# A change to a kernel

A Trainium2 kernel in raw Bass. Each change is traced through the code before it is run; then its result is given, and at the end why.

## The inputs

From the reference program:

~~~python
D_MODEL = 1024
BATCH = 1
SEQ = 512
DEPTH = 2
DEC_BATCH = 1
DEC_SEQ = 32
PAST_LEN = 128
CHUNK = 64
N_EVEN = (DEPTH + 1) // 2
N_ODD = DEPTH // 2
EPS = 1e-6
NEG_INF = -1e30
A_WIDTH = D_MODEL // 2
A_CONV = 3
B_HEADS = 8
B_KV_HEADS = 2
B_HEAD_DIM = 64
IDX_HEADS = 8
IDX_DIM = 32
TOPK_MAX = 256
Q_BLOCK = 128
REL_BUCKETS = 32
REL_MAX_DIST = 128
RNN_WIDTH = D_MODEL
RNN_BLOCKS = 8
RNN_BLOCK = RNN_WIDTH // RNN_BLOCKS
C_CONV = 4
RG_C = 8.0
MEM_LEN = 256
X_HEADS = 4
X_HEAD_DIM = D_MODEL // X_HEADS
D_FF = 2816
F_CONV = 3
EVEN_SIZES = (A_WIDTH, A_WIDTH, A_WIDTH, B_HEADS * B_HEAD_DIM, B_KV_HEADS * B_HEAD_DIM,
              B_KV_HEADS * B_HEAD_DIM, IDX_HEADS * IDX_DIM, IDX_DIM, IDX_HEADS)
EVEN_IN = 3 * A_WIDTH + B_HEADS * B_HEAD_DIM + 2 * B_KV_HEADS * B_HEAD_DIM + IDX_HEADS * IDX_DIM + IDX_DIM + IDX_HEADS
EVEN_OUT = A_WIDTH + B_HEADS * B_HEAD_DIM
kernel_name = "hybrid_streaming_conv_dsa_rglru_step"
~~~

The reference program's inputs, by name, type and shape:

~~~text
x_prompt: float32 [1, 512, 1024]
x_sample: float32 [1, 32, 1024]
cache_b_k: float32 [1, 1, 128, 2, 64]
cache_b_v: float32 [1, 1, 128, 2, 64]
cache_b_kidx: float32 [1, 1, 128, 32]
state_a_conv: float32 [1, 1, 2, 512]
state_c_conv: float32 [1, 1, 3, 1024]
state_c_h: float32 [1, 1, 1024]
state_ffn_conv: float32 [2, 1, 2, 2816]
cache_mem_k: float32 [2, 1, 256, 4, 256]
cache_mem_v: float32 [2, 1, 256, 4, 256]
mem_prompt: float32 [1, 256, 1024]
rel_table: float32 [32, 8]
g_mix: float32 [2, 1024]
w_in_even: float32 [1, 1024, 2600]
a_conv_w: float32 [1, 3, 512]
b_q_norm: float32 [1, 64]
b_k_norm: float32 [1, 64]
w_out_even: float32 [1, 1024, 1024]
w_in_odd: float32 [1, 1024, 2048]
c_conv_w: float32 [1, 4, 1024]
c_conv_b: float32 [1, 1024]
c_w_a: float32 [1, 8, 128, 128]
c_b_a: float32 [1, 1024]
c_w_i: float32 [1, 8, 128, 128]
c_b_i: float32 [1, 1024]
c_lambda: float32 [1, 1024]
w_out_odd: float32 [1, 1024, 1024]
g_mem: float32 [2, 1024]
g_x: float32 [2, 1024]
w_xq: float32 [2, 1024, 1024]
w_xk: float32 [2, 1024, 1024]
w_xv: float32 [2, 1024, 1024]
x_q_norm: float32 [2, 256]
x_k_norm: float32 [2, 256]
w_xo: float32 [2, 1024, 1024]
g_ffn: float32 [2, 1024]
w_up: float32 [2, 1024, 5632]
f_conv_w: float32 [2, 3, 2816]
f_conv_b: float32 [2, 2816]
w_down: float32 [2, 2816, 1024]
~~~

## The kernel

This version passes the check below. Parts that the changes do not touch are left out, as marked.

~~~python
import math
from contextlib import ExitStack
import numpy as np
import concourse.bass as bass
from concourse import mybir
P = 128
PROMPT, GAP, SAMPLE = 512, 4, 32
SS = PROMPT + GAP
T = SS + SAMPLE
H = T // 2
D, KT = 1024, 8
PAST = 128
DEPTH = 2
HEADS, HD, IDX_HEADS, IDX_DIM = 8, 64, 8, 32
XHEADS, MEM = 4, 256
FF_T, HALF_T = 22, 11
KEYS = PROMPT + PAST + SAMPLE
EPS = 1e-6
NEG = -1e30
TAKEN = -3e38
CHUNK_MAX = HALF_T * P
F32 = mybir.dt.float32
F32R = mybir.dt.float32r
BF16 = mybir.dt.bfloat16
ALU = mybir.AluOpType
ACT = mybir.ActivationFunctionType
AXX = mybir.AxisListType.X
PAR_FIELDS = [("g_mix", 16), ("g_x", 16), ("g_ffn", 16), ("g_mem", 16), ("xq", 4), ("xk", 4), ("bq", 1),
              ("bk", 1), ("a_w", 12), ("c_w", 32), ("c_b", 8), ("ba", 8), ("bi", 8), ("lam", 8),
              ("f_w", 132), ("f_b", 44), ("a_hist", 16), ("c_hist", 32), ("f_hist", 176), ("h0", 8), ("eps", 1)]
PAR = {}
# ... lines 32 to 35 left out
PAR_COLS = _at
A_TILES = 4
EVEN_HEAD = 9
PHASES = [("in_even", EVEN_HEAD + 5 * A_TILES, 1024), ("mv0", 8, 1024), ("out_even", 8, 1024),
# ... lines 40 to 44 left out
C0, T0, COLS = {}, {}, []
# ... lines 46 to 51 left out
N_CHUNKS, N_EVICTS = _c, _t
MK_AT = [[("in_even", EVEN_HEAD + 5 * (_m // 2) + 1 + 2 * (_m % 2)) for _m in range(8)], [("gate", 2 * _m) for _m in range(8)]]
MKC = [[C0[_p] + _i for _p, _i in _row] for _row in MK_AT]
MKT = [[T0[_p] + _i for _p, _i in _row] for _row in MK_AT]
DVE_LO = range(C0["mv0"] + 2, C0["mv0"] + 8)
QTILES = [(128 * j, 128, 0, 128 * (j + 1), 0 if j == 0 else 16) for j in range(4)] + [(SS, SAMPLE, PROMPT, PAST + SAMPLE, 5)]
TOPK_TILES = [1, 2, 3, 4]
SC_OFF = {1: 0, 2: 256, 3: 640, 4: 1152}
MB_OFF = {0: 0, 1: 128, 2: 384, 3: 768, 4: 1280}
BIAS_OFF = {0: 384, 1: 256, 2: 128, 3: 0, 4: 256}
IDX_STEPS = [(j, h) for j in TOPK_TILES for h in range(IDX_HEADS)]
TOPK_ROUNDS = [(j, r) for j in TOPK_TILES for r in range(QTILES[j][4])]
UNITS = [(j, n, t) for j in range(5) for t in range(4) for n in range(2)]
PAIRS = len(UNITS) // 2
STD_USES = [("n", 0), ("m", 0)] + [("h", u) for u in range(9)] + [("n", 1)] + [("h", u) for u in range(9, 13)] + [
    ("n", 2), ("n", 3)] + [("h", u) for u in range(13, 17)] + [("n", 4)] + [("h", u) for u in range(17, 21)] + [("n", 5)]
HN0 = {"in_even": 0, "mk0": 5, "xq0": 9, "mk1": 13, "xq1": 17}
READS = {"in_even": 0, "xq0": 1, "up0a": 2, "in_odd": 3, "xq1": 4, "up1a": 5}
FEEDS = {"out_even": 1, "xo0": 2, "down0b": 3, "out_odd": 4, "xo1": 5}
XUNITS = [0, 1, 2, 4, 3]
HN_BEFORE = [0, 9, 13, 13, 17, 21]
GAIN = [("g_mix", 0), ("g_x", 0), ("g_ffn", 0), ("g_mix", 8), ("g_x", 8), ("g_ffn", 8)]
class Steps:
    def __init__(self):
        self.base, self.local = 0, 0
    def next(self):
        self.local += 1
        return self.base + self.local
    def enter(self, i, per_turn):
        self.saved, self.per_turn = self.base + self.local, per_turn
        self.base, self.local = self.saved + i * per_turn, 0
    def leave(self, turns):
        assert self.local == self.per_turn, (self.local, self.per_turn)
        self.base, self.local = self.saved + turns * self.per_turn, 0
def build(nc, a, o, scratch, bands):
    ctx = ExitStack()
    with ctx:
        def at(name, shape, dt, offset):
            return nc.alloc_sbuf_tensor_at(name, shape, dt, offset=offset)
        def size(shape, dt):
            n = 2 if dt == BF16 else 4
            for s in shape[1:]:
                n *= s
            return -(-n // 32) * 32
        def pack(start, limit, items):
            out = []
            for name, shape, dt in items:
                out.append(at(name, shape, dt, start))
                start += size(shape, dt)
            assert start <= limit, (items[0][0], start, limit)
            return out
        tile_b = size([P, T], F32)
        X_AT = 16512
        XHL_AT = X_AT + KT * T * 4
        HHL_AT = XHL_AT + 2 * KT * T * 4
        HALF_B = size([P, HALF_T, T], F32)
        W_AT = HHL_AT + 2 * HALF_B
        C_AT = W_AT + 6 * CHUNK_MAX * 4
        END = 229344
        X = at("X", [P, KT, T], F32, X_AT)
        XH, XL = pack(XHL_AT, HHL_AT, [("XH", [P, KT, T], F32R), ("XL", [P, KT, T], F32R)])
        HH, HL = pack(HHL_AT, W_AT, [("HH", [P, HALF_T, T], F32R), ("HL", [P, HALF_T, T], F32R)])
        HTAIL, LTAIL = HHL_AT + KT * T * 4, HHL_AT + HALF_B + KT * T * 4
        WRAW = pack(W_AT, C_AT, [("WRAW0", [P, CHUNK_MAX], F32), ("WRAW1", [P, CHUNK_MAX], F32)])
        WHI = pack(W_AT + 2 * CHUNK_MAX * 4, C_AT, [("WHI0", [P, CHUNK_MAX], F32R), ("WHI1", [P, CHUNK_MAX], F32R)])
        WLO = pack(W_AT + 4 * CHUNK_MAX * 4, C_AT, [("WLO0", [P, CHUNK_MAX], F32R), ("WLO1", [P, CHUNK_MAX], F32R)])
# ... lines 118 to 122 left out
        M_AT = C_AT + sum(size(s, d) for _, s, d in consts)
        RSTD, PR, CST, CSTB, RM, RMC, SP, NSP, SPT, HB, GQ, FST, AST, CSTATE, HST, STAT = pack(C_AT, M_AT, consts)
        IDENT, ONES_D, ONES_X, ONES_B = (CST[:, 128 * i:128 * i + 128] for i in range(4))
        S_AT = M_AT + 4 * 8192
        MK, MV, CK, CV = pack(M_AT, S_AT, [("MK", [P, 8, MEM], F32), ("MV", [P, 2, D], F32), ("CK", [P, 8, MEM], F32),
                                           ("CV", [P, 2, D], F32)])
        MRAW = at("MRAW", [P, 8, MEM], F32, M_AT)
        SQ, SQA, STD = pack(S_AT, END, [("SQ", [P, 2, T], F32), ("SQA", [P, T], F32), ("STD", [P, T], F32)])
        S2 = S_AT + size([P, 2, T], F32) + 2 * tile_b
        IQ, KI, WQ = pack(M_AT + 8192, M_AT + 2 * 8192, [("IQ", [P, 2, T], F32), ("KI", [P, KEYS], F32), ("WQ", [P, 5, 8], F32)])
# ... lines 133 to 135 left out
        EB = at("EB", [P, 8, 512], F32, M_AT + 2 * 8192)
        BT, OH, RT, MSQ = pack(M_AT + 2 * 8192, S_AT, [("BT", [8, 640], F32), ("OH", [32, 640], F32),
                                                       ("RT", [32, 8], F32), ("MSQ", [P, 8, MEM], F32)])
        LG = [at("LG0", [P, 3, 512], F32, HTAIL), at("LG1", [P, 3, 512], F32, LTAIL)]
        UB, CB = pack(HTAIL, HHL_AT + HALF_B, [("UB", [P, 552], F32), ("CB", [P, T], F32)])
        RL, YC = pack(LTAIL, W_AT, [("RL", [P, 2, 512], F32), ("YC", [P, T], F32)])
        KWB = at("KWB", [P, T], F32, HTAIL + 2208)
        PTS = at("PTS", [P, 2, 2, 4, 4, P], F32, XHL_AT)
        MH = [at("MH0", [P, 8, MEM], F32R, HHL_AT + A_TILES * T * 4), at("MH1", [P, 8, MEM], F32R, M_AT + 2 * 8192)]
        ML = [at("ML0", [P, 8, MEM], F32R, HHL_AT + HALF_B + A_TILES * T * 4), at("ML1", [P, 8, MEM], F32R, M_AT + 3 * 8192)]
        QX = at("QX", [P, 8, T], F32, S2)
        PX0, PX1 = at("PX0", [P, 4, MEM], F32, HTAIL), at("PX1", [P, 4, MEM], F32, LTAIL)
        PTX = at("PTX", [P, 2, 2, 512], F32, XHL_AT)
        GB, YB, GE, H32 = pack(S2, END, [("GB", [P, 552], F32), ("YB", [P, T], F32), ("GE", [P, T], F32),
                                         ("H32", [P, T], F32)])
        RB, RA, RCV = pack(S2, END, [("RB", [P, 8, T], F32), ("RA", [P, 2, T], F32), ("RCV", [P, 552], F32)])
        RG = at("RG", [P, 8, T], F32, HHL_AT)
        RM2, RU = pack(HTAIL, HHL_AT + HALF_B, [("RM2", [P, 2, T], F32), ("RU", [P, T], F32)])
        RIG = at("RIG", [P, 2, T], F32, LTAIL)
        XHf, HHf, MHf = XH[:].bitcast(F32), HH[:].bitcast(F32), [m[:].bitcast(F32) for m in MH]
        WHIf = [w[:].bitcast(F32) for w in WHI]
        PS = nc.alloc_psum_tensor("PS", [P, 2, 2, 512], F32)
        AX = nc.alloc_psum_tensor("AX", [P, 4, 512], F32)
        PSB = PS[:].rearrange("p s h n -> p (s h) n")
        def score_bank(s, h):
            return PS[:, s % 2, h, :] if s else AX[:, 2 + h, :]
        def sem(name):
            return ctx.enter_context(nc.semaphore(name))
        raw_landed = [sem("raw_landed0"), sem("raw_landed1")]
        hi_done, lo_done, chunk_done, evicted = sem("hi_done"), sem("lo_done"), sem("chunk_done"), sem("evicted")
        par_landed, cst_landed, bias_in_landed = sem("par_landed"), sem("cst_landed"), sem("bias_in_landed")
        x_landed = [sem(f"x_landed{i}") for i in range(KT // 2)]
        mem_landed, kv_landed, cache_landed, out_stored = sem("mem_landed"), sem("kv_landed"), sem("cache_landed"), sem("out_stored")
# ... lines 169 to 172 left out
        hn_sq, hn_sum, hn_mm, hn_std, hn_out = sem("hn_sq"), sem("hn_sum"), sem("hn_mm"), sem("hn_std"), sem("hn_out")
# ... lines 174 to 176 left out
        vt_mm, vt_ready, idx_mm, relu_done, idx_sum = sem("vt_mm"), sem("vt_ready"), sem("idx_mm"), sem("relu_done"), sem("idx_sum")
        mb_ready, yc_ready, yh_even, yl_even = sem("mb_ready"), sem("yc_ready"), sem("yh_even"), sem("yl_even")
        qk_done, lg_ready, exp_done, p_ready = sem("qk_done"), sem("lg_ready"), sem("exp_done"), sem("p_ready")
        pt_done, pt_read, pv_done = sem("pt_done"), sem("pt_read"), sem("pv_done")
        xs_done, xnm, xexp, xp, xt_done = sem("xs_done"), sem("xnm"), sem("xexp"), sem("xp"), sem("xt_done")
        xt_read, xpv_done, xyh, xyl = sem("xt_read"), sem("xpv_done"), sem("xyh"), sem("xyl")
        gb_ready, gconv0, gconv, gelu_done = sem("gb_ready"), sem("gconv0"), sem("gconv"), sem("gelu_done")
        hh_ready, hl_ready = sem("hh_ready"), sem("hl_ready")
        lam_a, lam_v, rz_ready, rconv0, rx_ready = sem("lam_a"), sem("lam_v"), sem("rz_ready"), sem("rconv0"), sem("rx_ready")
        gates_mm, rxh, rxl, gates_read, r_ready, ta_done = sem("gates_mm"), sem("rxh"), sem("rxl"), sem("gates_read"), sem("r_ready"), sem("ta_done")
        m2_ready, mult_ready, scanned, gelu2, ry = sem("m2_ready"), sem("mult_ready"), sem("scanned"), sem("gelu2"), sem("ry")
        ryh, ryl = sem("ryh"), sem("ryl")
        def par(name, i=0, n=1):
            if isinstance(i, int):
                return PR[:, PAR[name][0] + i:PAR[name][0] + i + n]
            return PR[:, bass.ds(i + PAR[name][0], n)]
        def logits(u):
            return LG[u % 6 // 3][:, u % 3, :]
        def halves(ap):
            return ap.rearrange("p (h n) -> p h n", h=2)
        LEN = {p[0]: p[1] for p in PHASES}
        def key_mean(u):
            return AX[:, 0, :] if u < HN0["mk1"] else PS[:, MKT[1][0] % 2, 1, :]
        block = ctx.enter_context(nc.Block())
        @block.sync
        def _(sp):
            def load(c, src, cols, parity):
                if not isinstance(c, int) or c >= 2:
                    sp.wait_ge(lo_done, c - 1)
                sp.dma_start(WRAW[parity][:, 0:cols], src).then_inc(raw_landed[parity], 16)
            def stream(ph, first=0, last=None):
                c0 = C0[ph] + first
                with sp.Fori(0, ((LEN[ph] if last is None else last) - first) // 2) as i:
                    for k in range(2):
                        src = a["w_" + ph][i * 2 + (first + k)] if ph != "gate" else (a["w_gx"], a["w_gate"])[k][i]
                        load(i * 2 + (c0 + k), src, COLS[c0 + k], (c0 + k) % 2)
            def store(dst, src):
                sp.dma_start(dst, src).then_inc(out_stored, 16)
                return 1
            sp.dma_start(PR[:], a["par"]).then_inc(par_landed, 16)
# ... lines 217 to 241 left out
            stream("in_even", EVEN_HEAD + 4)
            sp.wait_ge(hn_out, HN0["in_even"] + 5)
            n += store(o["bk"][:, 0:PROMPT], KTT[:, 0:PROMPT])
            n += store(o["bk"][:, PROMPT:PROMPT + SAMPLE], KTT[:, PROMPT + PAST:KEYS])
            n += store(o["bv"], VF[:])
            n += store(o["bki"][:, 0:PROMPT], KI[0:32, 0:PROMPT])
            n += store(o["bki"][:, PROMPT:PROMPT + SAMPLE], KI[0:32, PROMPT + PAST:KEYS])
            sp.wait_ge(out_stored, 16 * n)
            stream("mv0")
            sp.wait_ge(yc_ready, A_TILES)
            n += store(o["a_state"], AST[:])
            stream("out_even")
            for l in range(DEPTH):
                if l == 1:
                    sp.dma_start(MRAW[:], a["mem"]).then_inc(mem_landed, 16)
                    stream("in_odd")
                    stream("gate")
                    stream("mv1")
                    stream("out_odd")
                    n += store(o["c_state"], CSTATE[:])
                    n += store(o["h_last"], HST[:])
                stream(f"xq{l}")
                sp.wait_ge(*((yl_even, A_TILES + 5) if l == 0 else (chunk_done, C0["out_odd"])))
                sp.dma_start(CK[:], a["cache_mk"][l]).then_inc(cache_landed, 16)
                sp.dma_start(CV[:], a["cache_mv"][l]).then_inc(cache_landed, 16)
                sp.wait_ge(hn_out, HN0[f"mk{l}"] + 4)
                n += store(o["mem_k"][l], MK[:])
                sp.wait_ge(evicted, T0[f"mv{l}"] + 2)
                n += store(o["mem_v"][l], MV[:])
                stream(f"xo{l}")
                for half in "ab":
                    stream(f"up{l}{half}")
                    stream(f"down{l}{half}")
                sp.wait_ge(gb_ready, FF_T * (l + 1))
                n += store(o["f_state"][l], FST[:])
                sp.wait_ge(out_stored, 16 * n)
            for m in range(KT):
                sp.wait_ge(evicted, T0["down1b"] + m + 1)
                n += store(o["y"][:, m, :], X[:, m, :])
            sp.wait_ge(out_stored, 16 * n)
        @block.gpsimd
        def _(pool):
            def lo(c, cols, parity):
                pool.wait_ge(hi_done, c + 1)
                pool.tensor_tensor(WLO[parity][:, 0:cols], WRAW[parity][:, 0:cols], WHIf[parity][:, 0:cols],
                                   ALU.subtract).then_inc(lo_done, 1)
            def unused_columns(first, last):
                pool.memset(HHf[:, first:last, PROMPT:SS], 0.0).then_inc(pool_init, 1)
                pool.memset(HL[:].bitcast(F32)[:, first:last, PROMPT:SS], 0.0).then_inc(pool_init, 1)
# ... lines 291 to 312 left out
        def _(act):
            def hi(c, parity, cols, turn):
                act.wait_ge(raw_landed[parity], turn * 16 + 16)
                if not isinstance(c, int) or c >= 2:
                    act.wait_ge(chunk_done, c - 1)
                act.activation(WHI[parity][:, 0:cols], WRAW[parity][:, 0:cols], ACT.Copy).then_inc(hi_done, 1)
            def ahead(c):
                if c + 2 < N_CHUNKS:
                    hi(c + 2, c % 2, COLS[c + 2], (c + 2) // 2)
            def norm_tile(norm, m, k):
                g, g0 = GAIN[norm]
                if not isinstance(m, int) or 8 * norm + m >= 2:
                    act.wait_ge(sq_summed, m + (8 * norm - 1))
                act.activation(XH[:, m, :], X[:, m, :], ACT.Copy, scale=par(g, m + g0)).then_inc(xh_ready, 1)
                act.activation(SQ[:, k, :], X[:, m, :], ACT.Square).then_inc(sq_ready, 1)
            def std_free(use):
                at_ = STD_USES.index(use)
                if at_:
                    act.wait_ge(std_read, at_)
            def std(norm):
                act.wait_ge(ssq_done, norm + 1)
                std_free(("n", norm))
                act.activation(halves(STD[:]), AX[:, 0:2, 0:H], ACT.Sqrt, bias=par("eps")).then_inc(std_ready, 1)
            def head_square(u, src, ready):
                act.wait_ge(evicted, ready)
                if u:
                    act.wait_ge(hn_mm, u)
                dst = SQ[:, 0, :] if u < 5 else SQ[:, :, 0:MEM] if src.shape[-1] == MEM else SQ[:]
                act.activation(dst, src, ACT.Square).then_inc(hn_sq, 1)
            def head_std(u, memory):
                act.wait_ge(hn_mm, u + 1)
                std_free(("h", u))
                out, src = (STD[:, 0:MEM], key_mean(u)[:, 0:MEM]) if memory else (halves(STD[:]), AX[:, 0:2, 0:H])
                act.activation(out, src, ACT.Sqrt, bias=par("eps")).then_inc(hn_std, 1)
            def residual(ph):
                norm, c0, t0 = FEEDS.get(ph), C0[ph], T0[ph]
                def tile(m, k):
                    if norm is not None:
                        act.wait_ge(evicted, m + (t0 + 1))
                        norm_tile(norm, m, k)
# ... lines 353 to 360 left out
            def memory_high(l, m):
                if m == 0:
                    act.wait_ge(mem_landed, 16 * (l + 1))
                act.activation(MH[l][:, m, :], MRAW[:, m, :], ACT.Copy, scale=par("g_mem", 8 * l + m)).then_inc(mh_ready, 1)
            def key_square(l, hd):
                head_square(HN0[f"mk{l}"] + hd, MK[:, 2 * hd:2 * hd + 2, :], MKT[l][2 * hd + 1] + 1)
# ... lines 367 to 405 left out
            def conv_high(t):
                act.wait_ge(yc_ready, t + 1)
                act.activation(HH[:, t, :], YC[:], ACT.Copy).then_inc(yh_even, 1)
            for t in range(A_TILES):
                i = c0 + EVEN_HEAD + 5 * t
# ... lines 411 to 429 left out
            def evict_pt(u):
# ... lines 431 to 436 left out
                if j < 4:
                    src = AX[:, u % 2, 0:kb * P].rearrange("p (k q) -> p k q", q=P)
                    act.activation(PTS[:, j % 2, n, 0:kb, t, :], src, ACT.Copy).then_inc(pt_read, 1)
                else:
                    act.activation(PTS[:, j % 2, n, 0, t, 0:nq], AX[:, u % 2, 0:nq], ACT.Copy)
                    act.activation(PTS[0:32, j % 2, n, 1, t, 0:nq], AX[0:32, u % 2, P:P + nq], ACT.Copy).then_inc(pt_read, 1)
            def evict_o(j):
                q0, nq = QTILES[j][0:2]
                act.wait_ge(pv_done, j + 1)
                src = AX[:, 2 + j % 2, 0:512].rearrange("p (t q) -> p t q", t=4)[:, :, 0:nq]
                act.activation(HH[:, 4:8, q0:q0 + nq], src, ACT.Copy).then_inc(yh_even, 1)
            for p in range(PAIRS + 4):
                if p < PAIRS:
# ... lines 450 to 461 left out
            def cross(l):
# ... lines 463 to 466 left out
                def exponentials(s):
                    nq, px = (P if XUNITS[s] < 4 else SAMPLE), (PX0, PX1)[s % 2]
                    act.wait_ge(xnm, b + s + 1)
                    if s >= 2:
                        act.wait_ge(xt_done, b + s - 1)
                    for i in range(4):
                        act.activation(px[0:nq, i, :], score_bank(s, i // 2)[0:nq, 256 * (i % 2):256 * (i % 2) + 256],
                                       ACT.Exp, scale=1.0 / 16, bias=STAT[0:nq, 2, 4 * s + i:4 * s + i + 1],
                                       accum_out=STAT[0:nq, 3, 4 * s + i:4 * s + i + 1]).then_inc(xexp, 1)
                for hd in range(XHEADS):
                    ahead(c0 + 2 * hd + 1)
                    head_square(u0 + hd, QX[:, 2 * hd:2 * hd + 2, :], t0 + 2 * hd + 2)
                    if hd == 2:
                        exponentials(0)
                    if hd < XHEADS - 1:
                        ahead(c0 + 2 * hd + 2)
                        head_std(u0 + hd, False)
                for s in range(1, 7):
                    if s < 5:
                        exponentials(s)
                    if s < 6:
                        v = s - 1
                        act.wait_ge(xt_done, b + v + 1)
                        if v >= 2:
                            act.wait_ge(xpv_done, b + v - 1)
                        if XUNITS[v] < 4:
                            act.activation(PTX[:, v % 2, :, :], AX[:, 0:2, :], ACT.Copy).then_inc(xt_read, 1)
                        else:
                            act.activation(PTX[:, v % 2, 0, 0:256], AX[:, 0, 0:256], ACT.Copy).then_inc(xt_read, 1)
                    if s == 1:
                        head_std(u0 + XHEADS - 1, False)
                    if s >= 2:
                        v, u = s - 2, XUNITS[s - 2]
                        act.wait_ge(xpv_done, b + v + 1)
                        if u < 4:
                            act.activation(HH[:, 2 * u:2 * u + 2, 0:PROMPT], AX[:, 2:4, :], ACT.Copy).then_inc(xyh, 1)
                        else:
                            act.activation(HH[:, 0:8, SS:T], AX[:, 2, 0:256].rearrange("p (m q) -> p m q", q=SAMPLE),
                                           ACT.Copy).then_inc(xyh, 1)
            def ffn_up(l, half):
                ph = f"up{l}{half}"
                c0, t0, f0 = C0[ph], T0[ph], HALF_T * "ab".index(half)
                q0 = FF_T * l + f0
                def tile(f, between):
                    act.wait_ge(gb_ready, f + (q0 + 1))
                    act.activation(YB[:], GB[:, 4:552], ACT.Identity, scale=par("f_w", f * 3 + (3 * q0 + 2)),
                                   bias=par("f_b", f + q0)).then_inc(gconv0, 1)
                    act.wait_ge(gconv, f + (q0 + 1))
                    act.activation(GE[:], YB[:], ACT.Gelu_apprx_tanh).then_inc(gelu_done, 1)
                    between()
                    act.wait_ge(evicted, f * 2 + (t0 + 2))
                    act.activation(HH[:, f, :], H32[:], ACT.Copy).then_inc(hh_ready, 1)
                ahead(c0)
                if half == "a":
# ... lines 521 to 527 left out
            def softplus():
                act.activation(SP[:], par("lam", 0, 8), ACT.Abs).then_inc(lam_a, 1)
                act.wait_ge(lam_a, 1)
                act.activation(SP[:], SP[:], ACT.Exp, scale=-1.0).then_inc(lam_a, 1)
            for l in range(DEPTH):
                if l == 1:
                    c0, t0 = C0["in_odd"], T0["in_odd"]
                    for m in range(KT):
# ... lines 536 to 541 left out
                        act.wait_ge(rx_ready, m + 1)
                        act.activation(HH[:, m, :], RB[:, m, :], ACT.Copy).then_inc(rxh, 1)
                        if 2 <= m < 6:
                            memory_high(1, 2 * m - 4)
# ... lines 546 to 594 left out
        def _(pe):
            def product(out, wh, wl, xh, xl, start, stop):
                for w, xs, first, last in ((wh, xh, start, False), (wh, xl, False, False), (wl, xh, False, stop)):
                    for dst, x in zip(out, xs):
                        ins = pe.matmul(dst, w, x, start=first, stop=last)
                return ins
            def chunk(c, parity, t, slot, kt, rh, rl, ready=None, base=0, skip=0):
                pe.wait_ge(lo_done, c + 1)
                if not isinstance(t, int) or t >= 2:
                    pe.wait_ge(evicted, t - 1)
                for k in range(kt):
                    if ready is not None:
                        pe.wait_ge(ready, base[k] if isinstance(base, list) else base + k + 1)
                    w = slice(skip + P * k, skip + P * k + P)
                    cut = [slice(0, H), slice(H, T)] if rh.shape[-1] == T else [slice(0, MEM)]
                    ins = product([PS[:, slot, i, 0:c_.stop - c_.start] for i, c_ in enumerate(cut)],
                                  WHI[parity][:, w], WLO[parity][:, w], [rh[:, k, c_] for c_ in cut],
                                  [rl[:, k, c_] for c_ in cut], k == 0, k == kt - 1)
                ins.then_inc(chunk_done, 1)
            def linear(ph, kt, rh, rl, ready, base, behind_first=None, first=0):
                c0, t0, n = C0[ph], T0[ph], LEN[ph]
                for m in (0, 1):
                    chunk(c0 + m, (c0 + m) % 2, t0 + m, (t0 + m) % 2, kt, rh, rl, ready if m == 0 else None, base)
                    if m == 0 and behind_first:
                        behind_first()
                with pe.Fori(1, n // 2) as i:
                    for k in range(2):
                        chunk(i * 2 + (c0 + k), (c0 + k) % 2, i * 2 + (t0 + k), (t0 + k) % 2, kt, rh, rl)
            def mean_square(norm):
                pe.wait_ge(sq_summed, 8 * norm + 8)
                if HN_BEFORE[norm]:
                    pe.wait_ge(hn_std, HN_BEFORE[norm])
                for i in range(2):
                    ins = pe.matmul(AX[:, i, 0:H], ONES_D, SQA[:, i * H:(i + 1) * H], start=True, stop=True)
                ins.then_inc(ssq_done, 1)
            def head_mean(u):
                if u < 5:
                    pe.wait_ge(hn_sq, u + 1)
                    cuts, src, ones = [(0, H), (H, T)], SQ[:, 0, :], ONES_B
                else:
                    pe.wait_ge(hn_sum, u - 4)
                    cuts = [(0, MEM)] if 5 <= u < 9 or 13 <= u < 17 else [(0, H), (H, T)]
                    src, ones = SQA[:], ONES_X
                if u:
                    pe.wait_ge(hn_std, u)
                for i, (lo_, hi_) in enumerate(cuts):
                    out = key_mean(u) if cuts[0][1] == MEM else AX[:, i, :]
                    ins = pe.matmul(out[:, 0:hi_ - lo_], ones, src[:, lo_:hi_], start=True, stop=True)
                ins.then_inc(hn_mm, 1)
            c0, t0 = C0["in_even"], T0["in_even"]
            def even_chunk(i):
                chunk(c0 + i, (c0 + i) % 2, t0 + i, (t0 + i) % 2, KT, XH, XL, xl_ready if i == 0 else None, 0)
# ... lines 647 to 685 left out
            def key_chunk(l, m):
                c, t = MKC[l][m], MKT[l][m]
                chunk(c, c % 2, t, t % 2, KT, MH[l], ML[l], ml_ready if m == 0 else None, 8 * l, COLS[c] - 1024)
# ... lines 689 to 766 left out
            def cross(l):
# ... lines 768 to 770 left out
                def scores(s):
                    u = XUNITS[s]
                    if s == 0 and l:
                        pe.wait_ge(xyl, b)
                    if s == 1:
                        pe.wait_ge(evicted, t0 + 8)
                    if s >= 3:
                        pe.wait_ge(xexp, 4 * (b + s) - 4)
                    pe.wait_ge(hn_out, u0 + min(u, 3) + 1)
                    if u == 4:
                        pe.wait_ge(cache_landed, 32 * (l + 1))
                    for i in range(4):
                        bank, cols = score_bank(s, i // 2), slice(256 * (i % 2), 256 * (i % 2) + 256)
                        for d in range(2):
                            if u < 4:
                                ins = pe.matmul(bank[:, cols], QX[:, 2 * u + d, P * i:P * i + P], MK[:, 2 * u + d, :],
                                                start=d == 0, stop=d == 1)
                            else:
                                ins = pe.matmul(bank[0:SAMPLE, cols], QX[:, 2 * i + d, SS:T], CK[:, 2 * i + d, :],
                                                start=d == 0, stop=d == 1)
                    ins.then_inc(xs_done, 1)
                def turn(s):
                    px = (PX0, PX1)[s % 2]
                    pe.wait_ge(xp, b + s + 1)
                    if s:
                        pe.wait_ge(xt_read, b + s)
                    if s < 2:
                        pe.wait_ge(hn_std, u0 + 3 + s)
                    for i in range(4):
                        for mb in range(2):
                            if XUNITS[s] < 4:
                                ins = pe.transpose(AX[:, mb, P * i:P * i + P], px[:, i, P * mb:P * mb + P], IDENT)
                            else:
                                at_ = 32 * (2 * i + mb)
                                ins = pe.transpose(AX[:, 0, at_:at_ + 32], px[0:32, i, P * mb:P * mb + P], IDENT[0:32, 0:32])
                    ins.then_inc(xt_done, 1)
                def values(s):
                    u = XUNITS[s]
                    pe.wait_ge(xt_read, b + s + 1)
                    if s or l:
                        pe.wait_ge(xyl, b + s)
                    if u < 4:
                        for d in range(2):
                            for mb in range(2):
                                ins = pe.matmul(AX[:, 2 + d, :], MV[:, mb, P * (2 * u + d):P * (2 * u + d) + P],
                                                PTX[:, s % 2, mb, :], start=mb == 0, stop=mb == 1)
                    else:
                        for m in range(8):
                            for mb in range(2):
                                at_ = 32 * (2 * (m // 2) + mb)
                                ins = pe.matmul(AX[:, 2, 32 * m:32 * m + 32], CV[:, mb, P * m:P * m + P],
                                                PTX[:, s % 2, 0, at_:at_ + 32], start=mb == 0, stop=mb == 1)
                    ins.then_inc(xpv_done, 1)
                for m in range(8):
                    chunk(c0 + m, (c0 + m) % 2, t0 + m, (t0 + m) % 2, KT, XH, XL, xl_ready if m == 0 else None, 8 * norm)
                    if m == 0:
                        mean_square(norm)
                    if m in (2, 4, 6):
                        head_mean(u0 + m // 2 - 1)
                    if m == 5:
                        scores(0)
                scores(1)
                turn(0)
                scores(2)
                pe.wait_ge(xt_read, b + 1)
                head_mean(u0 + 3)
                values(0)
                turn(1)
                for s in range(3, 5):
                    scores(s)
                    turn(s - 1)
                    values(s - 2)
# ... lines 843 to 846 left out
            for l in range(DEPTH):
                if l == 1:
# ... lines 849 to 865 left out
                    pe.wait_ge(gates_read, 16)
                    pe.wait_ge(hn_std, HN0["mk1"] + 4)
                    memory_values(1)
                    linear("out_odd", KT, HH, HL, ryl, 0)
# ... lines 870 to 878 left out
        def _(dve):
            steps = Steps()
            def link(ins):
                ins.then_inc(v_step, 1)
                dve.wait_ge(v_step, steps.next())
            def norm_tile(norm, m, k):
                g, g0 = GAIN[norm]
                dve.wait_ge(xh_ready, m + (8 * norm + 1))
                dve.scalar_tensor_tensor(XL[:, m, :], X[:, m, :], par(g, m + g0), XHf[:, m, :], ALU.mult,
                                         ALU.subtract).then_inc(xl_ready, 1)
                dve.wait_ge(sq_ready, m + (8 * norm + 1))
                if not isinstance(m, int) or 8 * norm + m:
                    dve.wait_ge(sq_summed, m + 8 * norm)
                dve.tensor_tensor(SQA[:], SQA[:], SQ[:, k, :], ALU.add).then_inc(sq_summed, 1)
            def zero_sum(norm):
                if norm:
                    dve.wait_ge(ssq_done, norm)
                    dve.wait_ge(hn_out, HN_BEFORE[norm])
                link(dve.memset(SQA[:], 0.0))
            def rstd(norm):
                dve.wait_ge(std_ready, norm + 1)
                dve.reciprocal(RSTD[:], STD[:]).then_inc(std_read, 1)
                dve.wait_ge(std_read, STD_USES.index(("n", norm)) + 1)
            def evict(c, t, slot, dst, wait=True):
                dve.wait_ge(chunk_done, c + 1)
                dve.tensor_tensor(halves(dst), PS[:, slot, :, 0:H], halves(RSTD[:]), ALU.mult).then_inc(evicted, 1)
            def head_sum(u, cols):
                dve.wait_ge(hn_sq, u + 1)
                dve.wait_ge(hn_out, u)
                dve.tensor_tensor(SQA[:, 0:cols], SQ[:, 0, 0:cols], SQ[:, 1, 0:cols], ALU.add).then_inc(hn_sum, 1)
            def head_rstd(u, cols):
                dve.wait_ge(hn_std, u + 1)
                if 0 < u < 5:
                    dve.wait_ge(hn_out, u)
                dve.reciprocal(SQA[:, 0:cols], STD[:, 0:cols]).then_inc(std_read, 1)
                dve.wait_ge(std_read, STD_USES.index(("h", u)) + 1)
            def memory_low(l, m):
                dve.wait_ge(mh_ready, 8 * l + m + 1)
                dve.scalar_tensor_tensor(ML[l][:, m, :], MRAW[:, m, :], par("g_mem", 8 * l + m), MHf[l][:, m, :], ALU.mult,
                                         ALU.subtract).then_inc(ml_ready, 1)
# ... lines 919 to 932 left out
            def even(i, dst):
                evict(c0 + i, t0 + i, (t0 + i) % 2, dst)
# ... lines 935 to 981 left out
            def topk(n):
                for _ in range(min(n, len(rounds))):
                    j, r = rounds.pop(0)
                    nq, nk, turns = QTILES[j][1], QTILES[j][3], QTILES[j][4]
                    sc = SC[0:nq, SC_OFF[j]:SC_OFF[j] + nk]
                    link(dve.max(M8[0:nq, :], sc))
                    link(dve.match_replace(sc, M8[0:nq, :], sc, TAKEN))
                    if r == turns - 1:
                        dve.tensor_scalar(MB[0:nq, MB_OFF[j]:MB_OFF[j] + nk], sc, TAKEN * 0.5, NEG, ALU.is_gt,
                                          ALU.mult).then_inc(mb_ready, 1)
            def key_tile(l, m):
                dve.wait_ge(chunk_done, MKC[l][m] + 1)
                dve.tensor_tensor(MK[:, m, :], PS[:, MKT[l][m] % 2, 0, 0:MEM], RM[:], ALU.mult).then_inc(evicted, 1)
            def key_head(l, hd):
                head_rstd(HN0[f"mk{l}"] + hd, MEM)
                for d in range(2):
                    ins = dve.scalar_tensor_tensor(MK[:, 2 * hd + d, :], MK[:, 2 * hd + d, :], par("xk", 2 * l + d),
                                                   SQA[:, 0:MEM], ALU.mult, ALU.mult)
                ins.then_inc(hn_out, 1)
            def memory_values(l, ch):
                dve.wait_ge(chunk_done, C0[f"mv{l}"] + 4 * ch + 4)
                for mb in range(2):
                    ins = dve.tensor_scalar(MV[:, mb, 512 * ch:512 * ch + 512], PS[:, (T0[f"mv{l}"] + ch) % 2, mb, :],
                                            RMC[:, mb:mb + 1], None, ALU.mult)
                ins.then_inc(evicted, 1)
            def conv_low(t):
                dve.wait_ge(yh_even, t + 1)
                dve.tensor_tensor(HL[:, t, :], YC[:], HHf[:, t, :], ALU.subtract).then_inc(yl_even, 1)
                dve.wait_ge(yl_even, t + 1)
# ... lines 1011 to 1054 left out
            for p in range(PAIRS + 4):
# ... lines 1056 to 1074 left out
                if p >= 7 and (p - 7) % 4 == 0:
# ... lines 1076 to 1078 left out
                    src = AX[:, 2 + j % 2, 0:512].rearrange("p (t q) -> p t q", t=4)[:, :, 0:nq]
                    dve.tensor_tensor(HL[:, 4:8, q0:q0 + nq], src, HHf[:, 4:8, q0:q0 + nq], ALU.subtract).then_inc(yl_even, 1)
            def residual(ph):
                c0, t0, norm = C0[ph], T0[ph], FEEDS.get(ph)
                if norm is not None:
                    zero_sum(norm)
                with dve.Fori(0, LEN[ph] // 2) as i:
                    for k in range(2):
                        m = i * 2 + k
                        dve.wait_ge(chunk_done, m + (c0 + 1))
                        dve.tensor_tensor(halves(X[:, m, :]), PS[:, (t0 + k) % 2, :, 0:H], halves(X[:, m, :]), ALU.add).then_inc(evicted, 1)
                        if norm is not None:
                            dve.wait_ge(evicted, m + (t0 + 1))
                            norm_tile(norm, m, k)
            residual("out_even")
            def cross(l):
                c0, t0, u0 = C0[f"xq{l}"], T0[f"xq{l}"], HN0[f"xq{l}"]
                rstd(READS[f"xq{l}"])
                def query_head(hd):
                    head_rstd(u0 + hd, T)
                    for d in range(2):
                        ins = dve.scalar_tensor_tensor(QX[:, 2 * hd + d, :], QX[:, 2 * hd + d, :], par("xq", 2 * l + d),
                                                       SQA[:], ALU.mult, ALU.mult)
                    ins.then_inc(hn_out, 1)
                b = 5 * l
                def normalise(s):
                    nq, px = (P if XUNITS[s] < 4 else SAMPLE), (PX0, PX1)[s % 2]
                    dve.wait_ge(xexp, 4 * (b + s) + 4)
                    rs = STAT[0:nq, 3, 4 * s:4 * s + 4]
                    link(dve.reciprocal(rs, rs))
                    dve.tensor_tensor(px[0:nq, :, :], px[0:nq, :, :], rs.unsqueeze(2).to_broadcast([nq, 4, MEM]),
                                      ALU.mult).then_inc(xp, 1)
                def maximum(s):
                    nq = P if XUNITS[s] < 4 else SAMPLE
                    dve.wait_ge(xs_done, b + s + 1)
                    src = (PS[0:nq, s % 2, :, :] if s else AX[0:nq, 2:4, :]).rearrange("p h (i n) -> p (h i) n", i=2)
                    nm = STAT[0:nq, 2, 4 * s:4 * s + 4]
                    link(dve.tensor_reduce(nm, src, AXX, ALU.max, negate=True))
                    dve.tensor_scalar(nm, nm, 1.0 / 16, None, ALU.mult).then_inc(xnm, 1)
                def low_part(s):
                    u = XUNITS[s]
                    dve.wait_ge(xyh, b + s + 1)
                    if u < 4:
                        dve.tensor_tensor(HL[:, 2 * u:2 * u + 2, 0:PROMPT], AX[:, 2:4, :], HHf[:, 2 * u:2 * u + 2, 0:PROMPT],
                                          ALU.subtract).then_inc(xyl, 1)
                    else:
                        dve.tensor_tensor(HL[:, 0:8, SS:T], AX[:, 2, 0:256].rearrange("p (m q) -> p m q", q=SAMPLE),
                                          HHf[:, 0:8, SS:T], ALU.subtract).then_inc(xyl, 1)
                for hd in range(XHEADS):
                    evict(c0 + 2 * hd, t0 + 2 * hd, (t0 + 2 * hd) % 2, QX[:, 2 * hd, :])
                    if hd == 3:
                        normalise(0)
                    elif hd:
                        query_head(hd - 1)
                    evict(c0 + 2 * hd + 1, t0 + 2 * hd + 1, (t0 + 1) % 2, QX[:, 2 * hd + 1, :])
                    if hd == 3:
                        query_head(2)
                    head_sum(u0 + hd, T)
                    if hd == 2:
                        maximum(0)
                maximum(1)
                for s in range(2, 8):
                    if s < 6:
                        normalise(s - 1)
                    if s >= 3:
                        low_part(s - 3)
                    if s < 5:
                        maximum(s)
                    if s == 2:
                        query_head(XHEADS - 1)
            def ffn_up(l, half):
# ... lines 1150 to 1155 left out
                with dve.Fori(0, HALF_T) as f:
                    steps.enter(f, 2)
                    dve.wait_ge(chunk_done, f * 2 + (c0 + 1))
                    dve.tensor_tensor(halves(GB[:, 4:552]), PS[:, t0 % 2, :, 0:H], halves(RSTD[:]), ALU.mult).then_inc(evicted, 1)
                    dve.wait_ge(evicted, f * 2 + (t0 + 1))
                    dve.tensor_copy(FST[:, f + f0, 0:2], GB[:, 2 + PROMPT:4 + PROMPT])
                    dve.tensor_copy(FST[:, f + f0, 2:4], GB[:, 550:552])
# ... lines 1163 to 1169 left out
                    dve.wait_ge(chunk_done, f * 2 + (c0 + 2))
                    dve.tensor_tensor(halves(H32[:]), PS[:, (t0 + 1) % 2, :, 0:H], halves(GE[:]), ALU.mult).then_inc(evicted, 1)
                    dve.wait_ge(hh_ready, f + (q0 + 1))
                    dve.tensor_tensor(HL[:, f, :], H32[:], HHf[:, f, :], ALU.subtract).then_inc(hl_ready, 1)
                steps.leave(HALF_T)
            def softplus():
# ... lines 1176 to 1190 left out
            for l in range(DEPTH):
                if l == 1:
# ... lines 1193 to 1195 left out
                    for m in range(KT):
                        if m:
                            dve.wait_ge(rxh, m)
                            dve.tensor_tensor(HL[:, m - 1, :], RB[:, m - 1, :], HHf[:, m - 1, :], ALU.subtract).then_inc(rxl, 1)
                        evict(c0 + m, t0 + m, (t0 + m) % 2, RCV[:, 4:552])
                        dve.wait_ge(evicted, t0 + m + 1)
                        dve.tensor_copy(CSTATE[:, m, 0:3], RCV[:, 1 + PROMPT:4 + PROMPT])
                        dve.tensor_copy(CSTATE[:, m, 3:6], RCV[:, 549:552])
# ... lines 1204 to 1261 left out
def _feature_major(x, np_):
    return np_.ascontiguousarray(x.T.reshape(-1, P, x.shape[0]).transpose(1, 0, 2))
def _tokens_up(y, cols):
    return y[:, :, cols].transpose(2, 1, 0).reshape(-1, y.shape[0] * y.shape[1])
def _chunks(w, kt):
    k, m = w.shape
    return w.reshape(kt, P, m // P, P).transpose(2, 1, 0, 3).reshape(m // P, P, kt * P)
# ... lines 1269 to 1282 left out
def kernel(**inputs):
# ... lines 1284 to 1290 left out
    def tokens(prompt, sample):
        gap = zeros((GAP, prompt.shape[1]), np.float32)
        return _feature_major(cat([prompt, gap, sample], 0), np)
# ... lines 1294 to 1299 left out
    def cols(v):
        return v.reshape(-1, P).T
    def taps(w):
        return w.reshape(w.shape[0], -1, P).transpose(2, 1, 0).reshape(P, -1)
    def hist(s):
        s = cat([s, zeros((4 - s.shape[0], s.shape[1]), np.float32)], 0)
        return taps(s)
# ... lines 1307 to 1350 left out
    ins = {k: nc.dram_tensor(f"in_{k}", v.shape, mybir.dt.from_np(v.dtype), kind="ExternalInput").ap()
# ... lines 1352 to 1355 left out
    outs = {k: nc.dram_tensor(f"out_{k}", s, F32, kind="ExternalOutput").ap() for k, s in shapes.items()}
    scratch = nc.dram_tensor("bias_vectors", (8, 640), F32, kind="Internal").ap()
    bands = nc.dram_tensor("bias_bands", (HEADS, P, 512), F32, kind="Internal").ap()
# ... lines 1359 to 1361 left out
    def state(s, first, n):
        return s[:, :, first:first + n].transpose(2, 1, 0).reshape(1, 1, n, -1)
# ... lines 1364 to 1376 left out
~~~

## The check

Each version is built for the chip and then run in the instruction-level simulator with its race detector on. The run must end, and the outputs must be finite and agree with the reference within bounds. A version can fail by a data race, a semaphore race, a deadlock, NaN or inf, wrong values, a read of memory that it has not written, or a refusal by the build. The simulator fills memory that was never written with NaN and refuses most reads of bytes that still belong to an earlier tile.

## Change 1, to the kernel above

~~~diff
--- before.py
+++ after.py
@@ -146,6 +146,10 @@
         QX = at("QX", [P, 8, T], F32, S2)
         PX0, PX1 = at("PX0", [P, 4, MEM], F32, HTAIL), at("PX1", [P, 4, MEM], F32, LTAIL)
         PTX = at("PTX", [P, 2, 2, 512], F32, XHL_AT)
+        PTH, PTL = pack(XHL_AT, HHL_AT, [("PTH", [P, 2, 2, 512], F32R), ("PTL", [P, 2, 2, 512], F32R)])
+        MVH = at("MVH", [P, 2, D], F32R, S2 + 8 * T * 4)
+        MVL = at("MVL", [P, 2, D], F32R, M_AT + 8192)
+        assert S2 + 8 * T * 4 + 8192 <= END
         GB, YB, GE, H32 = pack(S2, END, [("GB", [P, 552], F32), ("YB", [P, T], F32), ("GE", [P, T], F32),
                                          ("H32", [P, T], F32)])
         RB, RA, RCV = pack(S2, END, [("RB", [P, 8, T], F32), ("RA", [P, 2, T], F32), ("RCV", [P, 552], F32)])
@@ -180,6 +184,7 @@
         pt_done, pt_read, pv_done = sem("pt_done"), sem("pt_read"), sem("pv_done")
         xs_done, xnm, xexp, xp, xt_done = sem("xs_done"), sem("xnm"), sem("xexp"), sem("xp"), sem("xt_done")
         xt_read, xpv_done, xyh, xyl = sem("xt_read"), sem("xpv_done"), sem("xyh"), sem("xyl")
+        mvh_ready, mvl_ready, xt_low = sem("mvh_ready"), sem("mvl_ready"), sem("xt_low")
         gb_ready, gconv0, gconv, gelu_done = sem("gb_ready"), sem("gconv0"), sem("gconv"), sem("gelu_done")
         hh_ready, hl_ready = sem("hh_ready"), sem("hl_ready")
         lam_a, lam_v, rz_ready, rconv0, rx_ready = sem("lam_a"), sem("lam_v"), sem("rz_ready"), sem("rconv0"), sem("rx_ready")
@@ -195,6 +200,8 @@
         def halves(ap):
             return ap.rearrange("p (h n) -> p h n", h=2)
         LEN = {p[0]: p[1] for p in PHASES}
+        def low_turns(l, s):
+            return 4 * l + sum(u < 4 for u in XUNITS[0:s])
         def key_mean(u):
             return AX[:, 0, :] if u < HN0["mk1"] else PS[:, MKT[1][0] % 2, 1, :]
         block = ctx.enter_context(nc.Block())
@@ -260,14 +267,14 @@
                     stream("out_odd")
                     n += store(o["c_state"], CSTATE[:])
                     n += store(o["h_last"], HST[:])
+                sp.wait_ge(hn_out, HN0[f"mk{l}"] + 4)
+                n += store(o["mem_k"][l], MK[:])
+                sp.wait_ge(evicted, T0[f"mv{l}"] + 2)
+                n += store(o["mem_v"][l], MV[:])
                 stream(f"xq{l}")
                 sp.wait_ge(*((yl_even, A_TILES + 5) if l == 0 else (chunk_done, C0["out_odd"])))
                 sp.dma_start(CK[:], a["cache_mk"][l]).then_inc(cache_landed, 16)
                 sp.dma_start(CV[:], a["cache_mv"][l]).then_inc(cache_landed, 16)
-                sp.wait_ge(hn_out, HN0[f"mk{l}"] + 4)
-                n += store(o["mem_k"][l], MK[:])
-                sp.wait_ge(evicted, T0[f"mv{l}"] + 2)
-                n += store(o["mem_v"][l], MV[:])
                 stream(f"xo{l}")
                 for half in "ab":
                     stream(f"up{l}{half}")
@@ -476,6 +483,10 @@
                 for hd in range(XHEADS):
                     ahead(c0 + 2 * hd + 1)
                     head_square(u0 + hd, QX[:, 2 * hd:2 * hd + 2, :], t0 + 2 * hd + 2)
+                    if hd == 1:
+                        act.wait_ge(evicted, T0[f"mv{l}"] + 2)
+                        for mb in range(2):
+                            act.activation(MVH[:, mb, :], MV[:, mb, :], ACT.Copy).then_inc(mvh_ready, 1)
                     if hd == 2:
                         exponentials(0)
                     if hd < XHEADS - 1:
@@ -490,7 +501,7 @@
                         if v >= 2:
                             act.wait_ge(xpv_done, b + v - 1)
                         if XUNITS[v] < 4:
-                            act.activation(PTX[:, v % 2, :, :], AX[:, 0:2, :], ACT.Copy).then_inc(xt_read, 1)
+                            act.activation(PTH[:, v % 2, :, :], AX[:, 0:2, :], ACT.Copy).then_inc(xt_read, 1)
                         else:
                             act.activation(PTX[:, v % 2, 0, 0:256], AX[:, 0, 0:256], ACT.Copy).then_inc(xt_read, 1)
                     if s == 1:
@@ -794,6 +805,7 @@
                     pe.wait_ge(xp, b + s + 1)
                     if s:
                         pe.wait_ge(xt_read, b + s)
+                        pe.wait_ge(xt_low, low_turns(l, s))
                     if s < 2:
                         pe.wait_ge(hn_std, u0 + 3 + s)
                     for i in range(4):
@@ -810,10 +822,13 @@
                     if s or l:
                         pe.wait_ge(xyl, b + s)
                     if u < 4:
+                        pe.wait_ge(mvl_ready, 2 * l + 2)
+                        pe.wait_ge(xt_low, low_turns(l, s + 1))
                         for d in range(2):
+                            w = slice(P * (2 * u + d), P * (2 * u + d) + P)
                             for mb in range(2):
-                                ins = pe.matmul(AX[:, 2 + d, :], MV[:, mb, P * (2 * u + d):P * (2 * u + d) + P],
-                                                PTX[:, s % 2, mb, :], start=mb == 0, stop=mb == 1)
+                                ins = product([AX[:, 2 + d, :]], MVH[:, mb, w], MVL[:, mb, w], [PTH[:, s % 2, mb, :]],
+                                              [PTL[:, s % 2, mb, :]], mb == 0, mb == 1)
                     else:
                         for m in range(8):
                             for mb in range(2):
@@ -833,6 +848,7 @@
                 turn(0)
                 scores(2)
                 pe.wait_ge(xt_read, b + 1)
+                pe.wait_ge(xt_low, low_turns(l, 1))
                 head_mean(u0 + 3)
                 values(0)
                 turn(1)
@@ -1124,6 +1140,16 @@
                     else:
                         dve.tensor_tensor(HL[:, 0:8, SS:T], AX[:, 2, 0:256].rearrange("p (m q) -> p m q", q=SAMPLE),
                                           HHf[:, 0:8, SS:T], ALU.subtract).then_inc(xyl, 1)
+                def values_low(mb):
+                    dve.wait_ge(mvh_ready, 2 * l + mb + 1)
+                    dve.wait_ge(out_stored, 16 * (8, 13)[l])
+                    dve.tensor_tensor(MVL[:, mb, :], MV[:, mb, :], MVH[:].bitcast(F32)[:, mb, :], ALU.subtract).then_inc(mvl_ready, 1)
+                def turn_low(s):
+                    if XUNITS[s] < 4:
+                        dve.wait_ge(xt_read, b + s + 1)
+                        if s >= 2:
+                            dve.wait_ge(xpv_done, b + s - 1)
+                        dve.tensor_tensor(PTL[:, s % 2, :, :], AX[:, 0:2, :], PTX[:, s % 2, :, :], ALU.subtract).then_inc(xt_low, 1)
                 for hd in range(XHEADS):
                     evict(c0 + 2 * hd, t0 + 2 * hd, (t0 + 2 * hd) % 2, QX[:, 2 * hd, :])
                     if hd == 3:
@@ -1136,10 +1162,14 @@
                     head_sum(u0 + hd, T)
                     if hd == 2:
                         maximum(0)
+                        for mb in range(2):
+                            values_low(mb)
                 maximum(1)
                 for s in range(2, 8):
                     if s < 6:
                         normalise(s - 1)
+                    if s < 7:
+                        turn_low(s - 2)
                     if s >= 3:
                         low_part(s - 3)
                     if s < 5:
~~~

### Trace

1. Hunks in order.
   - PTH and PTL: F32R [P,2,2,512] packed at XHL_AT.
   - MVH: at S2+8·T·4. MVL: at M_AT+8192. One new assert.
   - Semaphores mvh_ready, mvl_ready, xt_low. Helper `low_turns`.
   - SP: the mem_k and mem_v stores and their two waits move ahead of `stream(f"xq{l}")`.
   - ACT: two MVH copies at hd==1. The evacuation of turns with unit<4 writes PTH instead of PTX.
   - PE: waits on xt_low in `turn`, before `head_mean(u0 + 3)` and in `values`. `values` waits on mvl_ready and calls `product`.
   - DVE: `values_low` after `maximum(0)`, `turn_low(s - 2)` in the s loop.

2. Addresses. T=548, so XH takes 8·548·4 = 17536 bytes. PTH is XHL_AT+0..8192 and PTL +8192..16384, both inside XH. PTX and PTH share an address, and one slot is 4096 bytes in each. MK, MV, CK and CV are 8192 bytes each from M_AT, so MVL lies exactly on MV. QX is 17536 bytes at S2, and MVH follows it without overlap.

3. Does MVH fit? S2 = S_AT+4384+4416 = M_AT+41568, so MVH ends at M_AT+67296. C_AT = 16512+17536+35072+48256+33792 = 151168. The assert therefore allows constants of at most 229344−151168−67296 = 10880 bytes. Their list (118-122) is left out. The visible uses give RSTD 2208, PR 559 columns (2240), CST 2048, about 1024 for RM, FST 352 and small tables. The total cannot be formed, and nothing printed exceeds the limit.

4. Who else uses MVH's bytes? RA starts at S2+17536, the same address, with RCV after it. Layer 0's MVH is read by PE in `values`, ahead of layer 0's down chunks, and the recurrent buffers are written after those chunks. Layer 1's MVH is written after `head_square(u0 + 1, ...)` has waited for evicted t0+4 of xq1, behind the whole recurrent block. GB, YB, GE and H32 end at S2+8832, below it. The buffers of lines 133-135 are left out; the attention work is behind the same eviction wait.

5. In-place MVL. `dve.tensor_tensor(MVL[:, mb, :], MV[:, mb, :], MVH..., ALU.subtract)` writes each element where it read it. Both inputs are in SBUF, and the Trainium skill's Vector page gives tensor_tensor no two-port mode, so the split-half overwrite hazard does not arise, and addresses coincide exactly anyway. ACT's read of MV[mb] is complete at mvh_ready 2l+mb+1. MV was filled by `memory_values`, and ACT waits evicted T0[mv]+2 first.

6. Could the mem_v store still be reading MV? The wait is out_stored 16·(8,13). Counting: bk 2, bv 1, bki 2 make 5; a_state 6; mem_k 7; mem_v 8. Layer 1: f_state[0] 9, c_state 10, h_last 11, mem_k 12, mem_v 13. The next store, f_state, is issued only after gb_ready from a later FFN. So 128 and 208 mean that every store issued so far has landed in full. The initial n is in omitted lines; the ten output names all appear in printed stores.

7. Can the moved SP waits starve xq? For l=0 SP needs hn_out 9 and evicted T0[mv0]+2 before streaming xq0. DVE's `zero_sum(1)` waits hn_out 9 before any out_even eviction, and mv0's evictions precede out_even in count. The first xq0 chunk is needed only at the end of out_even, whose later chunks need evictions. For l=1, `zero_sum(4)` waits hn_out 17 ahead of out_odd in the same way. Parts of ACT's residual and of key work are left out, but the printed norm and std orders (h8 before n1, h16 before n4) agree.

8. Does `values_low` block DVE in a cycle? ACT writes MVH before `head_std(u0 + 1)`, which DVE's `query_head(1)` already needed at hd==2. The mem_v store waits for nothing in xq. `exponentials(0)` needs `maximum(0)`, which is issued ahead of `values_low`. No circle forms.

9. First turn. `turn(0)` transposes into AX banks 0 and 1; xt_done b+1. ACT copies to PTH, xt_read b+1. DVE `turn_low(0)` waits xt_read b+1, so the two readers are not on the bank together. It subtracts PTX (the same bytes, float32 view) with one PSUM input, then xt_low 4l+1. PE holds `head_mean(u0 + 3)` on that value before rewriting banks 0 and 1. DVE reaches it after `normalise(1)`, which needs `exponentials(1)`; ACT issues that before the PTH copy. ACT's `head_std(u0+3)` follows, then DVE's `query_head(3)`. `maximum(2)` between needs only `scores(2)`, which PE issued before its xt_low wait. This chain runs.

10. Middle turn, s=2. `turn(2)` needs xp b+3 (`normalise(2)`, DVE trip 3), xt_read b+2, and xt_low 4l+2 from `turn_low(1)` on that trip. `turn_low(1)` needs xt_read b+2, from `turn(1)`, which needs `normalise(1)` and hn_std u0+4. `low_part(0)` needs `values(0)`, already issued by PE ahead of turn(1). `turn_low(2)` rewrites PTL slot 0 after xpv_done b+1, when values(0) has finished. ACT rewrites PTH slot 0 after the same value; turn(2) itself waited for xt_low 2, so DVE's read of the old PTX slot is over.

11. Last turns. XUNITS is [0,1,2,4,3], so low_turns gives 1,2,3,3,4 for s=1..5. The unit 4 turn adds none: `turn(4)` waits xt_low 4l+3, already met. `values(3)` uses PTX slot 1 after ACT's xpv_done b+2. `turn_low(4)` comes at DVE trip 6 and waits xt_read b+5 and xpv_done b+3; `values(2)` has by then had its xyl b+2 from trip 4. `values(4)` waits 4l+4. PE's closing lines 843-846 are left out; either order of turn(4) and values(3) meets its counts by DVE trip 5. Layer 1 starts at 4, equal to the four increments made.

12. Do PTH/PTL overwrite XH too early? PE has issued all eight xq chunks before `turn(0)`, and MATMULs complete in program order, so xt_done covers those reads. XH's next writer, the xo residual norm, waits for evicted tiles that PE makes after `values`.

13. Operand legality. `product` receives `[AX[:, 2 + d, :]]`, 512 fp32 columns, one bank; start is on the first hi·hi matmul at mb 0, stop on the lo·hi one at mb 1. Weights are [P,128] and moving operands [P,512], all F32R: MVH and PTH written by ACT, MVL and PTL by DVE under those names. Each d has its own bank, so the accumulation groups do not clear each other. The omitted lo·lo term is only a tiny error.

14. Weighing. The riskiest access is the in-place MVL write over MV while a store may be reading it; `dve.wait_ge(out_stored, 16 * (8, 13)[l])` closes it, with the stores moved ahead of xq so the wait can be met. The remaining doubt is the unseen constant total and initial n. The forecast is that the version passes.

Verdict before the run: it passes the check (chance of passing: 86 in 100).

### Result

The version read memory that it had not written, or went out of bounds.

~~~text
RuntimeError: Attempt to read data for sbuf tensor PTX_114 (id: 71) accessed memory that's potentially conflicting with
  - PTH_115 (line 90, 
~~~

## Trying a fix

The message refuses a read through `PTX_114` because its bytes conflict with `PTH_115`; it is cut after "line 90". `PTX` and `PTH` both start at `XHL_AT`, with 4096 bytes per slot. For turns with unit below 4, change 1 makes ACT write `PTH[:, v % 2, :, :]`. After the `xt_read` wait, `turn_low` reads the same slot as `PTX`, so the last write belongs to another tensor. Step 9 took the shared address for a float32 view; the order of events is right, the name is not. The repair must read `PTH` itself, bitcast to F32 as `MVH` is in `values_low`. Writing `PTX` again would only move the refusal to the matmuls that read `PTH`. The unit 4 turn writes and reads `PTX` under one name, so it stays.

~~~diff
--- before.py
+++ after.py
@@ -1150,5 +1150,6 @@
                         if s >= 2:
                             dve.wait_ge(xpv_done, b + s - 1)
-                        dve.tensor_tensor(PTL[:, s % 2, :, :], AX[:, 0:2, :], PTX[:, s % 2, :, :], ALU.subtract).then_inc(xt_low, 1)
+                        dve.tensor_tensor(PTL[:, s % 2, :, :], AX[:, 0:2, :], PTH[:].bitcast(F32)[:, s % 2, :, :],
+                                          ALU.subtract).then_inc(xt_low, 1)
                 for hd in range(XHEADS):
                     evict(c0 + 2 * hd, t0 + 2 * hd, (t0 + 2 * hd) % 2, QX[:, 2 * hd, :])
~~~

The subtraction now reads the tensor that ACT wrote, at the same address and slot, so no foreign owner remains. No wait, count or byte of space changes. What the first fault may have hidden is later: the `values` products, the PTX write of unit 4 over a PTH slot, and layer 1. Their waits on `xt_low`, `xpv_done` and `mvl_ready` appear to hold when recounted. The buffers of left-out lines 133-135 and the closing PE lines remain a small doubt. Chance of passing: 87 in 100.

The patched version passed the check.

The run confirms the cause: the renamed operand passes the check in both layers. The bytes, shape and float32 reading are the same as before, and every wait stands, so the program does the same work and only the check is quiet; the patched version was not run on a chip. It adds no order, gives up no overlap and keeps all of change 1. Unit 4's own `PTX` pair needs no mending.

## Why change 1 failed

The check's own rule decides: it refuses most reads of bytes that still belong to an earlier tile, and bytes belong to the allocation last written there, not to every allocation at that address. Before the change ACT wrote these turns as `PTX` and PE read them as `PTX`. By the code's addresses and waits, only the checker objects: same address, same layout, ordered by `xt_read`. No chip run was made.

The trace in hindsight. Step 9 went wrong: "It subtracts PTX (the same bytes, float32 view)". `PTX` is not a view of `PTH`; it is a separate allocation made by its own `at("PTX", ...)`.

Step 2 had already written "PTX and PTH share an address" and did not ask who owns the bytes at the read. Step 13 checked that `PTH` and other new operands were written "under those names", but left out `PTX`, the one operand of the new products' preparation read under another name than its writer's. Step 14 then called the in-place MVL write the riskiest access; the read of `PTX` was not among its doubts, and its forecast of a pass was wrong.

The printed code showed the pattern: a float32 read of an F32R tensor goes through `XHf`, `HHf`, `MHf` or `WHIf`, each a bitcast of the written tensor, and `values_low` uses `MVH[:].bitcast(F32)`. With the check's stated refusal, that settles it before the run.

The addresses of step 2, the order of events in step 9 and the `low_turns` values of step 11 hold, and the patched version rests on them unchanged.

To carry over. When a write is moved from one tensor to another allocated over the same bytes, check that every remaining read uses the writer's tensor or a bitcast of it. Under this check, an equal address and a correct semaphore do not make the old name readable.
